# A change to a kernel

A Trainium2 kernel in raw Bass. Each change is traced through the code before it is run; then its result is given, and at the end why.

## The inputs

From the reference program:

~~~python
D_MODEL = 1024
BATCH = 1
SEQ = 1024
DEPTH = 2
DEC_BATCH = 8
DEC_SEQ = 1
PAST_LEN = 2048
PAGE_SIZE = 128
N_MIXERS = 2
N_MLA_LAYERS = (DEPTH + N_MIXERS - 1) // N_MIXERS
N_SWA_LAYERS = DEPTH // N_MIXERS
NORM_EPS = 1e-6
NEG_INF = -1e30
MLA_HEADS = 16
Q_LORA = 512
KV_LORA = 256
QK_NOPE = 128
QK_ROPE = 64
V_HEAD = 128
ROPE_THETA = 10000.0
MLA_QBLOCK = 128
MLA_WIDTH = MLA_HEADS * V_HEAD
MLA_IN = Q_LORA + KV_LORA + QK_ROPE + MLA_WIDTH
MLA_SCALE = 1.0 / math.sqrt(QK_NOPE + QK_ROPE)
SWA_HEADS = 16
SWA_KV_HEADS = 4
SWA_GROUP = SWA_HEADS // SWA_KV_HEADS
SWA_HEAD_DIM = 64
WINDOW = 128
SWA_Q = SWA_HEADS * SWA_HEAD_DIM
SWA_KV = SWA_KV_HEADS * SWA_HEAD_DIM
SWA_IN = 2 * SWA_Q + 2 * SWA_KV
SWA_SCALE = 1.0 / math.sqrt(SWA_HEAD_DIM)
kernel_name = 'hybrid_mla_swa_sink_decoder_step'
_drawn_inputs = setup_inputs
def setup_inputs(seed: int = 0) -> dict:
    key = jax.random.key(seed)
    ks = jax.random.split(key, 24)
    n_pages = PAST_LEN // PAGE_SIZE
    n_used = DEC_BATCH * n_pages
    n_phys = (5 * n_used + 3) // 4
    swa_buf = min(WINDOW, PAST_LEN)
    def nrm(k, shape, scale=1.0):
        return jax.random.normal(k, shape, jnp.float32) * scale
    def gain(k, shape):
        return 1.0 + 0.05 * jax.random.normal(k, shape, jnp.float32)
    perm = jax.random.permutation(ks[0], n_phys)
    page_table = perm[:n_used].reshape(DEC_BATCH, n_pages).astype(jnp.int32)
    return {
        'x_prompt': nrm(ks[1], (BATCH, SEQ, D_MODEL)),
        'x_sample': nrm(ks[2], (DEC_BATCH, DEC_SEQ, D_MODEL)),
        'cache_ckv': nrm(ks[3], (N_MLA_LAYERS, n_phys, PAGE_SIZE, KV_LORA)),
        'cache_kpe': nrm(ks[4], (N_MLA_LAYERS, n_phys, PAGE_SIZE, QK_ROPE)),
        'state_swa_k': nrm(ks[5], (N_SWA_LAYERS, DEC_BATCH, swa_buf, SWA_KV_HEADS, SWA_HEAD_DIM)),
        'state_swa_v': nrm(ks[6], (N_SWA_LAYERS, DEC_BATCH, swa_buf, SWA_KV_HEADS, SWA_HEAD_DIM)),
        'page_table': page_table,
        'pre_norm': gain(ks[7], (DEPTH, D_MODEL)),
        'post_norm': gain(ks[8], (DEPTH, D_MODEL)),
        'mla_w_in': nrm(ks[9], (N_MLA_LAYERS, D_MODEL, MLA_IN), D_MODEL ** -0.5),
        'mla_q_norm': gain(ks[10], (N_MLA_LAYERS, Q_LORA)),
        'mla_w_qb': nrm(ks[11], (N_MLA_LAYERS, Q_LORA, MLA_HEADS, QK_NOPE + QK_ROPE), Q_LORA ** -0.5),
        'mla_kv_norm': gain(ks[12], (N_MLA_LAYERS, KV_LORA)),
        'mla_w_uk': nrm(ks[13], (N_MLA_LAYERS, KV_LORA, MLA_HEADS, QK_NOPE), KV_LORA ** -0.5),
        'mla_w_uv': nrm(ks[14], (N_MLA_LAYERS, KV_LORA, MLA_HEADS, V_HEAD), KV_LORA ** -0.5),
        'mla_w_o': nrm(ks[15], (N_MLA_LAYERS, MLA_WIDTH, D_MODEL), MLA_WIDTH ** -0.5),
        'swa_w_in': nrm(ks[16], (N_SWA_LAYERS, D_MODEL, SWA_IN), D_MODEL ** -0.5),
        'swa_sinks': nrm(ks[17], (N_SWA_LAYERS, SWA_HEADS)),
        'swa_w_o': nrm(ks[18], (N_SWA_LAYERS, SWA_Q, D_MODEL), SWA_Q ** -0.5),
    }
def setup_inputs(seed=0):
    import zlib
    import numpy as np
    out = dict(_drawn_inputs(seed))
    spreads = {}
    factors = {}
    for name, (base, spread) in spreads.items():
        noise = np.random.default_rng([zlib.crc32(name.encode()), seed]).standard_normal(out[name].shape)
        drawn = base * np.exp(spread * noise) if base else spread * noise
        out[name] = __import__('jax').numpy.asarray(drawn.astype(out[name].dtype))
    for name, factor in factors.items():
        out[name] = (out[name] * factor).astype(out[name].dtype)
    return out
~~~

## The kernel

This version passes the check below. Parts that the changes do not touch are left out, as marked.

~~~python
from contextlib import ExitStack
import concourse.bass as bass
from concourse import mybir
P = 128
D = 1024
SEQ, DEC = 1024, 8
TOK = SEQ + DEC
NT = SEQ // P
KT = D // P
CH = TOK // 3
H = 16
QL, KVL, ROPE, NOPE = 512, 256, 64, 128
PAST, PAGE = 2048, 128
NPG = PAST // PAGE
# ... lines 15 to 19 left out
PGW = KVL + ROPE
# ... lines 21 to 26 left out
R32 = mybir.dt.float32r
# ... lines 28 to 31 left out
ds = bass.ds
def ge(eng, sem, value):
    if not isinstance(value, int) or value > 0:
        eng.wait_ge(sem, value)
def pairs(eng, n, body):
    body(0)
    if n > 1:
        with eng.Fori(1, n) as i:
            body(i)
# ... lines 41 to 69 left out
def job_matmuls(nc, w, slot, ps, bank, xh, xl, k0, start, stop):
    for k in range(KT):
        first, last = start and k == 0, stop and k == KT - 1
# ... lines 73 to 82 left out
def phase_mla_in(nc, a, g):
    ps = g.ps
    with ExitStack() as st:
        def sb(name, shape, dt=F32):
            return st.enter_context(nc.sbuf_tensor(name, shape, dt))
        def sem(name):
            return st.enter_context(nc.semaphore(name))
# ... lines 90 to 98 left out
        stat = sb("a_stat", [P, 2, 3])
        consts_in, consts_made = sem("a_consts_in"), sem("a_consts_made")
        x_in = [sem(f"a_x_in{u}") for u in range(2)]
        squared, rooted, inverted, scaled = sem("a_squared"), sem("a_rooted"), sem("a_inverted"), sem("a_scaled")
# ... lines 103 to 142 left out
        def _(act):
# ... lines 144 to 191 left out
            for c in range(6):
                ge(act, ss_done, c + 1)
                width = QL if c < 3 else KVL
# ... lines 195 to 332 left out
N_PT = sum(m + 1 for m in range(GRP))
N_BEFORE = [sum(k + 1 for k in range(m)) for m in range(GRP)]
def pt_bank(m, c):
    return 4 + (N_BEFORE[m] + c) % 2
def phase_mla_heads(nc, a, g):
    ps = g.ps
    with ExitStack() as st:
        def sb(name, shape, dt=F32):
            return st.enter_context(nc.sbuf_tensor(name, shape, dt))
        def sem(name):
            return st.enter_context(nc.semaphore(name))
# ... lines 344 to 351 left out
        prob = sb("b_prob", [P, 2, SEQ])
        pth, ptl = sb("b_pth", [P, NT * 2 * P], R32), sb("b_ptl", [P, NT * 2 * P], R32)
        ov, oh, ol = sb("b_ov", [P, 2, 2 * P]), sb("b_oh", [P, 2, 2 * P], R32), sb("b_ol", [P, 2, 2 * P], R32)
        stat = sb("b_stat", [P, 2, 4])
# ... lines 356 to 363 left out
        scored, maxed, exped, inverted, normed = (sem("b_scored"), sem("b_maxed"), sem("b_exped"),
                                                  sem("b_inverted"), sem("b_normed"))
        turned, pt_hi, pt_lo = sem("b_turned"), sem("b_pt_hi"), sem("b_pt_lo")
        mixed, gated, o_hi, o_lo = sem("b_mixed"), sem("b_gated"), sem("b_o_hi"), sem("b_o_lo")
# ... lines 368 to 388 left out
        def _(sp):
# ... lines 390 to 398 left out
            def body(i):
                for u in range(2):
                    load_gate(2 * i + u, u)
                    load(2 * i + u + 2)
# ... lines 403 to 407 left out
        def _(pool):
# ... lines 409 to 416 left out
            def cut_output(h, m):
# ... lines 418 to 420 left out
                nc.gpsimd.tensor_tensor(oh[:, v, :], ov[:, v, :], g.ones[:, 0:1].to_broadcast([P, 2 * P]),
                                        ALU.mult).then_inc(o_hi, 1)
# ... lines 423 to 443 left out
        def _(act):
            ge(act, mask_in, 16)
            nc.scalar.activation(maskr[:], mask[:], ACT.Copy).then_inc(mask_ok, 1)
            def project(h, u, j):
                what, c = PJ[j]
                n = N_PJ * h + j
                cols = slice(c * CH, (c + 1) * CH)
                if what == "qn":
                    ge(act, pj_done, n + 1)
                    if c == 2:
                        nc.scalar.activation(g.qs_nope[:, ds(h, 1), :].rearrange("p a n -> p (a n)"),
                                             ps[:, 7, CH - DEC:CH], ACT.Copy, scale=MLA_SCALE).then_inc(kept, 1)
                    nc.scalar.activation(qh[:, u, cols], ps[:, 7, 0:CH], ACT.Copy, scale=MLA_SCALE).then_inc(pj_hi, 1)
                elif what == "qr":
                    ge(act, pj_rot, 3 * h + c + 1)
                    nc.scalar.activation(qr[0:ROPE, u, cols], rot[:, 2, :], ACT.Copy, scale=MLA_SCALE).then_inc(pj_hi, 1)
                    if c == 2:
                        nc.scalar.activation(g.qs_rope[:, ds(h, 1), :].rearrange("p a n -> p (a n)"),
                                             rot[:, 2, CH - DEC:CH], ACT.Copy, scale=MLA_SCALE).then_inc(kept, 1)
# ... lines 463 to 466 left out
            def attend(h, u, what, m):
                if what == "score":
# ... lines 469 to 471 left out
                    nc.scalar.activation(prob[:, r, 0:keys],
                                         ps[:, 2 * r:2 * r + 2, :].rearrange("p b n -> p (b n)")[:, 0:keys],
                                         ACT.Exp, bias=stat[:, r, 0:1], accum_out=stat[:, r, 1:2]).then_inc(exped, 1)
                elif what == "turn":
                    ge(act, mixed, GRP * h + m)
                    for c in range(m + 1):
                        cols, n = (512 if c < m else 384), N_PT * h + N_BEFORE[m] + c
                        ge(act, turned, n + 1)
                        nc.scalar.activation(pth[:, c * 512:c * 512 + cols], ps[:, pt_bank(m, c), 0:cols], ACT.Copy).then_inc(pt_hi, 1)
            for j in range(N_PJ):
                project(0, 0, j)
            def body(i):
                for u in range(2):
                    h = 2 * i + u
                    head_steps(lambda what, m: attend(h, u, what, m), lambda j: project(h + 1, 1 - u, j))
            pairs(act, H // 2, body)
        @block.vector
        def _(dve):
            def project(h, u, j):
                what, c = PJ[j]
                n = N_PJ * h + j
                cols = slice(c * CH, (c + 1) * CH)
# ... lines 494 to 498 left out
                elif what == "qr":
                    ge(dve, pj_done, n + 1)
                    ge(dve, kept, 2 * h)
                    nc.vector.tensor_tensor(rot[:, 0, :], ps[0:ROPE, 7, 0:CH], g.cs[0:ROPE, cols], ALU.mult).then_inc(pj_mul, 1)
                    nc.vector.tensor_tensor(rot[:, 1, :], ps[ROPE:P, 7, 0:CH], g.cs[ROPE:P, cols], ALU.mult).then_inc(pj_mul, 1)
# ... lines 504 to 514 left out
            def norm(h, m):
                n, r, keys = Q_TILES * h + m, m % 2, (m + 1) * P
                ge(dve, exped, n + 1)
                nc.vector.reciprocal(stat[:, r, 2:3], stat[:, r, 1:2]).then_inc(inverted, 1)
                ge(dve, inverted, n + 1)
                nc.vector.tensor_scalar(prob[:, r, 0:keys], prob[:, r, 0:keys], stat[:, r, 2:3], None,
                                        ALU.mult).then_inc(normed, 1)
            def attend(i, u, what, m):
                h = 2 * i + u
                if what == "score":
                    n, r, keys = Q_TILES * h + m, m % 2, (m + 1) * P
                    ge(dve, scored, n + 1)
                    nc.vector.tensor_reduce(stat[:, r, 0:1],
                                            ps[:, 2 * r:2 * r + 2, :].rearrange("p b n -> p (b n)")[:, 0:keys],
                                            AX.X, ALU.max, negate=True).then_inc(maxed, 1)
# ... lines 530 to 532 left out
                elif what == "turn":
                    for c in range(m + 1):
                        cols, n = (512 if c < m else 384), N_PT * h + N_BEFORE[m] + c
# ... lines 536 to 539 left out
                else:
# ... lines 541 to 544 left out
                    nc.vector.tensor_tensor(ov[:, m % 2, :], ps[:, 6, 0:2 * P], gate[:, u, m * 2 * P:(m + 1) * 2 * P],
                                            ALU.mult).then_inc(gated, 1)
            for j in range(N_PJ):
                project(0, 0, j)
            def body(i):
                for u in range(2):
                    h = 2 * i + u
                    head_steps(lambda what, m: attend(i, u, what, m), lambda j: project(h + 1, 1 - u, j))
            pairs(dve, H // 2, body)
        @block.tensor
        def _(pe):
            def project(h, u, j):
# ... lines 557 to 573 left out
                else:
                    for t in range(4):
                        for k in range(2):
                            o = QW + 2 * P + k * P
                            cols = slice((4 * c + t) * P, (4 * c + t + 1) * P)
# ... lines 579 to 582 left out
            def attend(h, u, what, m):
# ... lines 584 to 601 left out
                elif what == "turn":
                    ge(pe, normed, Q_TILES * h + 2 * m + 2)
                    for c in range(m + 1):
                        n, bank = N_PT * h + N_BEFORE[m] + c, pt_bank(m, c)
                        ge(pe, pt_lo, n - 1)
                        for b in range(2):
                            for q in range(2):
# ... lines 609 to 611 left out
                                mm = nc.tensor.transpose(ps[:, bank, col:col + P],
                                                         prob[:, q, (2 * c + b) * P:(2 * c + b + 1) * P], g.ident[:])
                        mm.then_inc(turned, 1)
                else:
# ... lines 616 to 618 left out
                        ge(pe, pj_ready, N_PJ * (h + 1))
                    for k in range(2 * m + 2):
                        wide = 2 * P if k < 2 * m + 1 else P
                        col, v = k * 2 * P, slice(k * P, (k + 1) * P)
                        for x, (vt, pt) in enumerate(((vh, pth), (vh, ptl), (vl, pth))):
                            mm = nc.tensor.matmul(ps[:, 6, 2 * P - wide:2 * P], vt[:, u, v], pt[:, col:col + wide],
                                                  start=k == 0 and x == 0, stop=k == 2 * m + 1 and x == 2)
                    mm.then_inc(mixed, 1)
            ge(pe, mask_ok, 1)
            for j in range(N_PJ):
                project(0, 0, j)
            def body(i):
                for u in range(2):
# ... lines 632 to 637 stand in the diff
    with ExitStack() as st:
        def sb(name, shape, dt=F32):
# ... lines 640 to 710 stand in the diff
            ge(act, q_made, 1)
            for c in range(2):
                nc.scalar.activation(q_lat[:, c].rearrange("p b h -> p h b"),
                                     ps[:, 0, c * P:(c + 1) * P].rearrange("p (h b) -> p h b", b=DEC),
# ... lines 715 to 721 stand in the diff
                nc.scalar.activation(q_b[0:ROPE, u, 2, :], q_rot[:, ds(b, 1), :].rearrange("p a h -> p (a h)"),
                                     ACT.Copy).then_inc(b_copied, 1)
                nc.scalar.activation(k_b[:, u, 0:2], g.ckv_s[:, 0:2, ds(b, 1)].rearrange("p c a -> p (c a)"),
                                     ACT.Copy).then_inc(b_copied, 1)
                nc.scalar.activation(k_b[0:ROPE, u, 2:3], g.ckv_s[0:ROPE, 2, ds(b, 1)], ACT.Copy).then_inc(b_copied, 1)
                for c in range(4):
                    n, v = 4 * b + c, c % 2
# ... lines 729 to 751 stand in the diff
                    ge(dve, s_done, 5 * b + c - 1 if c > 1 else 5 * b - 3 + c)
# ... lines 753 to 805 stand in the diff
                    ge(pe, t_lat, n + 1)
                    ge(pe, t_rot, n + 1)
                    ge(pe, s_read, 5 * b + c)
                    if c == 0:
                        ge(pe, b_copied, 4 * (b + 1))
                    nc.tensor.matmul(ps[r, 6, :], q_b[:, u, 0, :], turned[:, v, 0, :], start=True, stop=False)
                    nc.tensor.matmul(ps[r, 6, :], q_b[:, u, 1, :], turned[:, v, 1, :], start=False, stop=False)
                    nc.tensor.matmul(ps[r, 6, :], q_b[0:ROPE, u, 2, :], turned[0:ROPE, v, 2, :], start=False,
                                     stop=True).then_inc(s_done, 1)
                turn(0)
                turn(1)
                score(0)
                turn(2)
                score(1)
# ... lines 820 to 857 stand in the diff
        w = Weights(nc, st, tag)
        read = st.enter_context(nc.semaphore(f"{tag}_read"))
        block = st.enter_context(nc.Block())
        @block.sync
        def _(sp):
            load_weights(nc, sp, w, a["w_tiles"], base, KT * halves)
        @block.gpsimd
        def _(pool):
            split_weights(nc, pool, w, g.ones, KT * halves)
        @block.scalar
        def _(act):
            def body(i):
                for u in range(2):
                    ge(act, w.used, halves * (2 * i + u + 1))
                    nc.scalar.activation(g.mt[:, ds(2 * i + u, 1), :].rearrange("p a (c n) -> p (a c) n", c=3),
                                         psum3(ps, u), ACT.Copy).then_inc(read, 1)
            pairs(act, KT // 2, body)
        @block.tensor
        def _(pe):
            def body(i):
                for u in range(2):
                    j = 2 * i + u
                    ge(pe, read, j - 1)
                    for s in range(halves):
                        slot = s if halves == 2 else u
                        ge(pe, w.split, halves * j + s + 1)
                        job_matmuls(nc, w, slot, ps, 3 * u, xh, xl, s * KT, s == 0, s == halves - 1).then_inc(w.used, 1)
            pairs(pe, KT // 2, body)
def phase_norms(nc, a, g, layer):
    ps, tag = g.ps, f"n{layer}"
    more = layer == 0
    with ExitStack() as st:
        def sb(name, shape, dt=F32):
            return st.enter_context(nc.sbuf_tensor(f"{tag}_{name}", shape, dt))
        def sem(name):
            return st.enter_context(nc.semaphore(f"{tag}_{name}"))
# ... lines 894 to 896 left out
        stat, stat2 = sb("stat", [P, 2, 3]), sb("stat2", [P, 2, 3])
        post_in, negated = sem("post_in"), sem("negated")
        res_in = [sem(f"res_in{u}") for u in range(2)]
        turned, squared, rooted, inverted, normed, summed = (sem("turned"), sem("squared"), sem("rooted"),
                                                             sem("inverted"), sem("normed"), sem("summed"))
# ... lines 902 to 927 left out
        if more:
            @block.gpsimd
            def _(pool):
                def body(i, u, rows):
                    t = 2 * i + u
                    ge(pool, x_hi, t + 1)
                    nc.gpsimd.tensor_tensor(g.xl[:, :, ds(t * P, rows)],
                                            x_g[:, u, :].rearrange("p (k n) -> p k n", k=KT)[:, :, 0:rows],
                                            g.xh[:, :, ds(t * P, rows)].bitcast(F32), ALU.subtract).then_inc(x_lo, 1)
                tiles(pool, body)
        @block.scalar
        def _(act):
# ... lines 940 to 947 left out
            def body(i, u, rows):
                t = 2 * i + u
                ge(act, turned, t + 1)
                nc.scalar.activation(junk[0:rows, :].rearrange("p (b n) -> p b n", b=2), ps[0:rows, 2 * u:2 * u + 2, :],
                                     ACT.Square, accum_out=stat[0:rows, u, 0:1]).then_inc(squared, 1)
                ge(act, squared, t + 1)
                ge(act, inverted, t - 1)
                nc.scalar.activation(stat[0:rows, u, 1:2], stat[0:rows, u, 0:1], ACT.Sqrt, scale=1.0 / D,
                                     bias=g.eps[0:rows]).then_inc(rooted, 1)
                store(i, u, rows)
                if more:
                    nc.scalar.activation(junk[0:rows], h1[0:rows, u, :], ACT.Square,
                                         accum_out=stat2[0:rows, u, 0:1]).then_inc(squared2, 1)
                    ge(act, squared2, t + 1)
                    ge(act, inverted2, t - 1)
                    nc.scalar.activation(stat2[0:rows, u, 1:2], stat2[0:rows, u, 0:1], ACT.Sqrt, scale=1.0 / D,
                                         bias=g.eps[0:rows]).then_inc(rooted2, 1)
                    ge(act, gained, t + 1)
                    nc.scalar.activation(g.xh[:, :, ds(t * P, rows)],
                                         x_g[:, u, :].rearrange("p (k n) -> p k n", k=KT)[:, :, 0:rows],
                                         ACT.Copy).then_inc(x_hi, 1)
# ... lines 969 to 972 left out
        def _(dve):
            ge(dve, post_in, 32 if more else 16)
            if more:
                nc.vector.tensor_scalar(g.nsinks[:], g.sinks[:], -1.0, None, ALU.mult).then_inc(negated, 1)
            def body(i, u, rows):
                t = 2 * i + u
                ge(dve, rooted, t + 1)
                nc.vector.reciprocal(stat[0:rows, u, 2:3], stat[0:rows, u, 1:2]).then_inc(inverted, 1)
                ge(dve, inverted, t + 1)
                nc.vector.scalar_tensor_tensor(out=y[0:rows, u, :].rearrange("p (b n) -> p b n", b=2),
                                               in0=ps[0:rows, 2 * u:2 * u + 2, :], scalar=stat[0:rows, u, 2:3],
                                               in1=post[0:rows].rearrange("p (b n) -> p b n", b=2),
                                               op0=ALU.mult, op1=ALU.mult).then_inc(normed, 1)
                ge(dve, normed, t + 1)
                ge(dve, res_in[u], 16 * (i + 1))
                ge(dve, stored[u], 16 * i)
                nc.vector.tensor_tensor(h1[0:rows, u, :], y[0:rows, u, :], res[0:rows, u, :], ALU.add).then_inc(summed, 1)
                if more:
                    ge(dve, rooted2, t + 1)
                    nc.vector.reciprocal(stat2[0:rows, u, 2:3], stat2[0:rows, u, 1:2]).then_inc(inverted2, 1)
                    ge(dve, inverted2, t + 1)
                    ge(dve, turned2, t - 1)
                    nc.vector.tensor_scalar(x_s[0:rows, u, :], h1[0:rows, u, :], stat2[0:rows, u, 2:3], None,
                                            ALU.mult).then_inc(scaled, 1)
                    ge(dve, turned2, t + 1)
                    ge(dve, x_lo, t - 1)
                    nc.vector.tensor_tensor(x_g[:, u, :].rearrange("p (k n) -> p k n", k=KT)[:, :, 0:rows],
                                            ps[:, 4 + 2 * u:6 + 2 * u, :].rearrange("p b (k n) -> p (b k) n", k=4)[:, :, 0:rows],
                                            g.gains[:, KT:2 * KT].unsqueeze(2).to_broadcast([P, KT, rows]),
                                            ALU.mult).then_inc(gained, 1)
# ... lines 1003 to 1024 left out
def phase_swa_in(nc, a, g):
    ps = g.ps
    NQ = 8
    with ExitStack() as st:
        def sb(name, shape, dt=F32):
            return st.enter_context(nc.sbuf_tensor(name, shape, dt))
        def sem(name):
            return st.enter_context(nc.semaphore(name))
# ... lines 1033 to 1035 left out
        hi, read, kept, zeroed = sem("f_hi"), sem("f_read"), sem("f_kept"), sem("f_zeroed")
# ... lines 1037 to 1047 left out
        def _(act):
            def query(i):
                for u in range(2):
# ... lines 1051 to 1053 left out
                    nc.scalar.activation(g.q_s[:, ds(j, 1), :].rearrange("p a n -> p (a n)"),
                                         ps[:, 3 * u + 2, CH - DEC:CH], ACT.Copy, scale=SWA_SCALE).then_inc(kept, 1)
                    nc.scalar.activation(chunks(q_h[:, u, :]), psum3(ps, u), ACT.Copy, scale=SWA_SCALE).then_inc(hi, 1)
# ... lines 1057 to 1115 left out
def phase_swa_attention(nc, a, g):
    ps = g.ps
# ... lines 1118 to 1120 left out
    with ExitStack() as st:
        def sb(name, shape, dt=F32):
            return st.enter_context(nc.sbuf_tensor(name, shape, dt))
        def sem(name):
            return st.enter_context(nc.semaphore(name))
# ... lines 1126 to 1130 left out
        prob = sb("s_prob", [P, 2, D])
# ... lines 1132 to 1134 left out
        stat = sb("s_stat", [P, 2, 4, 4])
# ... lines 1136 to 1141 left out
        scored, maxed, sunk, exped = sem("s_scored"), sem("s_maxed"), sem("s_sunk"), sem("s_exped")
        summed, inverted, normed = sem("s_summed"), sem("s_inverted"), sem("s_normed")
        turned, pt_hi, pt_lo, mixed, gated = (sem("s_turned"), sem("s_pt_hi"), sem("s_pt_lo"), sem("s_mixed"), sem("s_gated"))
# ... lines 1145 to 1228 left out
        def _(dve):
# ... lines 1230 to 1243 left out
            def tail(r, n):
                gp, ab, half = UNITS[n]
                unit, v, b = NU * r + n, n % 2, ab * 64
                ge(dve, pt_hi, unit + 1)
                nc.vector.tensor_tensor(ptl[:].rearrange("p (b n) -> p b n", b=2), ps[:, 4:6, :],
                                        pth[:].rearrange("p (b n) -> p b n", b=2).bitcast(F32), ALU.subtract).then_inc(pt_lo, 1)
                ge(dve, mixed, unit + 1)
                if ab == 0 and half == 0:
                    ge(dve, y_lo, 2 * r + gp - 1)
                nc.vector.tensor_tensor(ov[b:b + 64, gp, half * 512:(half + 1) * 512], ps[b:b + 64, 6 + v, :],
                                        gate[b:b + 64, gp, half * 512:(half + 1) * 512], ALU.mult).then_inc(gated, 1)
# ... lines 1255 to 1279 left out
        def _(pe):
# ... lines 1281 to 1316 left out
            def turn_and_mix(r, n):
# ... lines 1318 to 1334 left out
                mm.then_inc(mixed, 1)
# ... lines 1336 to 1342 left out
def phase_swa_samples(nc, a, g):
    ps = g.ps
    with ExitStack() as st:
        def sb(name, shape, dt=F32):
            return st.enter_context(nc.sbuf_tensor(name, shape, dt))
        def sem(name):
            return st.enter_context(nc.semaphore(name))
        ks, vs = sb("t_ks", [P, DEC, 256]), sb("t_vs", [P, DEC, 256])
        kst = sb("t_kst", [P, DEC, 2, P])
        sc_t, sc, pt = sb("t_sc_t", [P, P]), sb("t_sc", [P, P]), sb("t_pt", [P, P])
        bias = sb("t_bias", [P, P])
        sink = sb("t_sink", [P, 1])
        stat = sb("t_stat", [P, 6])
# ... lines 1356 to 1359 left out
        chain, exped, p_turned, p_copied, mixed, gated, y_hi, y_lo = (sem(n) for n in (
# ... lines 1361 to 1376 left out
        def _(act):
# ... lines 1378 to 1387 left out
            nc.scalar.activation(stat[:, 2:3], stat[:, 0:1], ACT.Exp, bias=sink[:]).then_inc(exped, 1)
            ge(act, p_turned, 1)
            nc.scalar.activation(pt[:], ps[:, 6, 0:P], ACT.Copy).then_inc(p_copied, 1)
            ge(act, gated, 2)
            nc.scalar.activation(g.xh[:, :, SEQ:TOK], ov[:], ACT.Copy).then_inc(y_hi, 1)
        @block.vector
        def _(dve):
# ... lines 1395 to 1398 left out
            nc.vector.tensor_reduce(stat[:, 5:6], sc[:], AX.X, ALU.max, negate=True).then_inc(chain, 1)
            ge(dve, chain, 1)
            nc.vector.tensor_scalar(stat[:, 4:5], sink[:], -1.0, None, ALU.mult).then_inc(biased, 1)
            ge(dve, biased, 2)
            nc.vector.tensor_tensor(stat[:, 0:1], stat[:, 5:6], stat[:, 4:5], ALU.min).then_inc(chain, 1)
            ge(dve, exped, 1)
            nc.vector.tensor_tensor(stat[:, 1:2], stat[:, 1:2], stat[:, 2:3], ALU.add).then_inc(chain, 1)
            ge(dve, chain, 3)
            nc.vector.reciprocal(stat[:, 3:4], stat[:, 1:2]).then_inc(chain, 1)
            ge(dve, chain, 4)
            nc.vector.tensor_scalar(sc[:], sc[:], stat[:, 3:4], None, ALU.mult).then_inc(chain, 1)
            ge(dve, mixed, 1)
            for ab in range(2):
                r = slice(ab * 64, ab * 64 + 64)
                nc.vector.tensor_tensor(ov[r], ps[r, 7, 0:P].rearrange("p (b q e) -> p q b e", b=DEC, e=2)[:, :, :, ab],
                                        g.sgate_s[r], ALU.mult).then_inc(gated, 1)
            ge(dve, y_hi, 1)
            nc.vector.tensor_tensor(g.xl[:, :, SEQ:TOK], ov[:], g.xh[:, :, SEQ:TOK].bitcast(F32), ALU.subtract).then_inc(y_lo, 1)
        @block.tensor
        def _(pe):
# ... lines 1419 to 1433 left out
            pe.drain().then_inc(scored, 1)
            ge(pe, s_copied, 2)
            nc.tensor.transpose(ps[:, 0, 0:P], sc_t[:], g.ident[:]).then_inc(s_turned, 1)
            ge(pe, chain, 5)
            nc.tensor.transpose(ps[:, 6, 0:P], sc[:], g.ident[:]).then_inc(p_turned, 1)
# ... lines 1439 to 1444 left out
            mm.then_inc(mixed, 1)
# ... lines 1446 to 1452 left out
def program(nc, a):
    g = Globals()
    with ExitStack() as ctx:
        g.o_out = [ctx.enter_context(nc.semaphore(f"o_out{u}")) for u in range(2)]
        g.xo_in = ctx.enter_context(nc.semaphore("xo_in"))
        first_sem = min(nc.free_semaphores)
        def sb(st, name, shape, dt=F32):
            return st.enter_context(nc.sbuf_tensor(name, shape, dt))
        def scratch(name, shape, dt=F32):
            return nc.dram_tensor(name, shape, dt, kind="Internal").ap()
        g.ps = ctx.enter_context(nc.psum_tensor("ps", [P, 8, 512], F32))
        g.gate_dram = scratch("gate_scratch", [H, P, SEQ])
        g.oh_dram, g.ol_dram = scratch("oh_scratch", [H, P, SEQ]), scratch("ol_scratch", [H, P, SEQ])
        g.h1_dram = scratch("h1_scratch", [TOK, D])
# ... lines 1467 to 1469 left out
        g.ident, g.identr, g.ones = sb(ctx, "ident", [P, P]), sb(ctx, "identr", [P, P], R32), sb(ctx, "ones", [P, P])
        g.eps = sb(ctx, "eps", [P, 1])
        g.gains = sb(ctx, "gains", [P, 22])
        with ExitStack() as layer:
            g.gate_s = sb(layer, "gate_s", [P, H, DEC])
            g.qs_nope = sb(layer, "qs_nope", [P, H + 1, DEC])
            g.qs_rope = sb(layer, "qs_rope", [ROPE, H + 1, DEC])
            g.ckv_s = sb(layer, "ckv_s", [P, 3, DEC])
            with ExitStack() as st:
                g.cs = sb(st, "cs", [P, TOK])
                over = nc.sbuf_base
                g.cqh, g.cql = sb(st, "cqh", [P, 4, TOK], R32), sb(st, "cql", [P, 4, TOK], R32)
                g.cq_alias = nc.alloc_sbuf_tensor_at("cq_alias", [P, 8 * TOK], F32, offset=over)
                g.ckvh, g.ckvl = sb(st, "ckvh", [P, 2, SEQ], R32), sb(st, "ckvl", [P, 2, SEQ], R32)
                g.krh = sb(st, "krh", [P, SEQ], R32)
                g.krl = sb(st, "krl", [ROPE, SEQ], R32)
                phase_mla_in(nc, a, g)
# ... lines 1487 to 1494 stand in the diff
            g.k_h, g.k_l = sb(layer, "k_h", [P, 2, P + SEQ], R32), sb(layer, "k_l", [P, 2, P + SEQ], R32)
            g.kT, g.vT = sb(layer, "kT", [P, 2, TOK]), sb(layer, "vT", [P, 2, TOK])
            g.q_s, g.sgate_s = sb(layer, "q_s", [P, 8, DEC]), sb(layer, "sgate_s", [P, 8, DEC])
            g.sinks, g.nsinks = sb(layer, "sinks", [P, H]), sb(layer, "nsinks", [P, H])
            g.xh, g.xl = sb(layer, "xh", [P, KT, TOK], R32), sb(layer, "xl", [P, KT, TOK], R32)
            phase_norms(nc, a, g, 0)
            phase_swa_in(nc, a, g)
            phase_swa_attention(nc, a, g)
            phase_swa_samples(nc, a, g)
            phase_out(nc, a, g, "h", B_SO, g.xh, g.xl, 1)
            phase_norms(nc, a, g, 1)
_OUTS = [("y_prompt", (1, SEQ, D)), ("y_sample", (DEC, 1, D)), ("new_ckv_prompt", (1, 1, SEQ, KVL)),
         ("new_kpe_prompt", (1, 1, SEQ, ROPE)), ("new_ckv_sample", (1, DEC, 1, KVL)),
         ("new_kpe_sample", (1, DEC, 1, ROPE)), ("new_swa_k_prompt", (1, 1, P, 4, 64)),
         ("new_swa_v_prompt", (1, 1, P, 4, 64)), ("new_swa_k_sample", (1, DEC, P, 4, 64)),
         ("new_swa_v_sample", (1, DEC, P, 4, 64))]
def layouts(np, x):
    def tiles(w):
        rows, cols = w.shape
        return w.reshape(rows // D, KT, P, cols // P, P).transpose(3, 0, 2, 1, 4).reshape(-1, P, D)
# ... lines 1515 to 1521 left out
    cols = (heads[:, None] * 64 + np.arange(64)[None, :]).reshape(-1)
# ... lines 1523 to 1575 left out
~~~

## The check

Each version is built for the chip and then run in the instruction-level simulator with its race detector on. The run must end, and the outputs must be finite and agree with the reference within bounds. A version can fail by a data race, a semaphore race, a deadlock, NaN or inf, wrong values, a read of memory that it has not written, or a refusal by the build. The simulator fills memory that was never written with NaN and refuses most reads of bytes that still belong to an earlier tile. The race detector takes semaphore waits and drains, with what follows from them, as order. Queue order serves between TensorE's matmuls and transposes, except in the row-tile case below; on another engine it does not order a compute instruction's write after an earlier compute instruction's read, whatever the distance. It also counts as data races, when nothing orders them, two engines on one PSUM bank and 32-partition quadrant, reads included; two matmuls from different row tiles of one tiling mode into one bank and quadrant; and two Pool instructions in which different Q7 cores both read or both write the same 16 partitions, the cores being counted from each operand's start partition. A wait on an engine's compute instruction covers its earlier compute instructions. Most reads of SBUF or PSUM bytes last written under another tensor's name are refused, padding included.

## Change 1, to the kernel above

~~~diff
--- before.py
+++ after.py
@@ -632,6 +632,8 @@
                     h = 2 * i + u
                     head_steps(lambda what, m: attend(h, u, what, m), lambda j: project(h + 1, 1 - u, j))
             pairs(pe, H // 2, body)
+SLOTS = 4
+SELF = (NPG + 1) * H
 def phase_mla_samples(nc, a, g):
     ps = g.ps
     SW = PAST + 1
@@ -640,71 +642,70 @@
             return st.enter_context(nc.sbuf_tensor(name, shape, dt))
         def sem(name):
             return st.enter_context(nc.semaphore(name))
+        over = nc.sbuf_base
+        pages = sb("c_pages", [P, SLOTS, NPG, PGW])
+        xo_l = nc.alloc_sbuf_tensor_at("c_xo_l", [P, H, TOK], R32, offset=over)
         table = sb("c_table", [1, DEC * NPG], I32)
-        pages = sb("c_pages", [P, 2, NPG, PGW])
         turned = sb("c_turned", [P, 2, 3, 512])
         prob = sb("c_prob", [48, SW + 3])
         pt = sb("c_pt", [P, (NPG + 1) * H])
-        wk = sb("c_wk", [P, 2, KVL])
+        wk = sb("c_wk", [P, H, KVL])
         q_lat = sb("c_q_lat", [P, 2, DEC, H])
         q_rot = sb("c_q_rot", [ROPE, DEC, H])
         q_b, k_b = sb("c_q_b", [P, 2, 3, H]), sb("c_k_b", [P, 2, 3])
-        o_lat = sb("c_o_lat", [P, DEC, 2, H])
+        o_rows = sb("c_o_rows", [48, DEC // 2, KVL])
+        o_lat = sb("c_o_lat", [P, DEC // 2, 2, 3, H])
         o_s = sb("c_o_s", [P, H, DEC])
         stat = sb("c_stat", [48, 4])
-        new_row = sb("c_new_row", [1, 2, KVL])
+        new_row = sb("c_new_row", [1, SLOTS, KVL])
         table_in, xo_in = sem("c_table_in"), g.xo_in
-        page_in = [sem(f"c_page_in{u}") for u in range(2)]
-        wk_in = [sem(f"c_wk_in{u}") for u in range(2)]
-        wk_used = sem("c_wk_used")
+        page_in = [sem(f"c_page_in{s}") for s in range(SLOTS)]
+        wk_in = sem("c_wk_in")
+        cleared, rows_turned, lat_kept = sem("c_cleared"), sem("c_rows_turned"), sem("c_lat_kept")
         q_made, q_kept = sem("c_q_made"), sem("c_q_kept")
         b_copied = sem("c_b_copied")
         t_done, t_lat, t_rot = sem("c_t_done"), sem("c_t_lat"), sem("c_t_rot")
         s_done, s_read = sem("c_s_done"), sem("c_s_read")
-        maxed, exped, inverted, normed = sem("c_maxed"), sem("c_exped"), sem("c_inverted"), sem("c_normed")
+        maxed, exped, inverted = sem("c_maxed"), sem("c_exped"), sem("c_inverted")
         p_turned, p_copied, mixed, o_kept, tail_begun = (sem("c_p_turned"), sem("c_p_copied"), sem("c_mixed"),
                                                        sem("c_o_kept"), sem("c_tail_begun"))
         out_made, out_gated, out_hi, out_lo = sem("c_out_made"), sem("c_out_gated"), sem("c_out_hi"), sem("c_out_lo")
         block = st.enter_context(nc.Block())
         def order(eng, lead, tail):
-            lead(0, 0, 0)
-            def body(i):
-                lead(i, 2 * i + 1, 1)
-                tail(i, 2 * i, 0)
-                lead(i + 1, 2 * i + 2, 0)
-                tail(i, 2 * i + 1, 1)
-            pairs(eng, DEC // 2 - 1, body)
-            last = DEC // 2 - 1
-            lead(last, DEC - 1, 1)
-            tail(last, DEC - 2, 0)
-            tail(last, DEC - 1, 1)
+            def body(j):
+                lead(j, SLOTS * j, 0)
+                for s in range(1, SLOTS):
+                    lead(j, SLOTS * j + s, s)
+                    tail(j, SLOTS * j + s - 1, s - 1)
+                tail(j, SLOTS * j + SLOTS - 1, SLOTS - 1)
+            pairs(eng, DEC // SLOTS, body)
         @block.sync
         def _(sp):
             nc.sync.dma_start(table[:], a["page_table"].rearrange("(o b) n -> o (b n)", o=1)).then_inc(table_in, 16)
-            def load_wk(name, n, h):
-                ge(sp, wk_used, n - 1)
-                nc.sync.dma_start(wk[:, n % 2, :], a[name][h]).then_inc(wk_in[n % 2], 16)
-            for h in range(H):
-                load_wk("w_uk_turned", h, h)
+            nc.sync.dma_start(wk[:], a["w_uk_turned"].rearrange("h p k -> p h k")).then_inc(wk_in, 16)
             ge(sp, table_in, 16)
-            def load_pages(b, u):
-                ge(sp, mixed, b - 1)
-                nc.sync.dma_start(new_row[:, u, :], a["new_ckv_sample"][0, ds(b, 1), 0, :]).then_inc(page_in[u], 16)
+            def load_pages(b, s):
+                ge(sp, mixed, b - SLOTS + 1)
+                nc.sync.dma_start(new_row[:, s, :], a["new_ckv_sample"][0, ds(b, 1), 0, :]).then_inc(page_in[s], 16)
                 for n in range(NPG):
                     page = nc.sync.value_load(table[0:1, ds(b * NPG + n, 1)], min_val=0,
                                               max_val=a["cache_ckv"].shape[1] - 1)
-                    nc.sync.dma_start(pages[:, u, n, 0:KVL], a["cache_ckv"][0, ds(page, 1)].rearrange("a p c -> (a p) c")
-                                      ).then_inc(page_in[u], 16)
-                    nc.sync.dma_start(pages[:, u, n, KVL:PGW], a["cache_kpe"][0, ds(page, 1)].rearrange("a p c -> (a p) c")
-                                      ).then_inc(page_in[u], 16)
-            pairs(sp, DEC // 2, lambda i: [load_pages(2 * i + u, u) for u in range(2)])
-            for h in range(H):
-                load_wk("w_uv_heads", H + h, h)
+                    nc.sync.dma_start(pages[:, s, n, 0:KVL], a["cache_ckv"][0, ds(page, 1)].rearrange("a p c -> (a p) c")
+                                      ).then_inc(page_in[s], 16)
+                    nc.sync.dma_start(pages[:, s, n, KVL:PGW], a["cache_kpe"][0, ds(page, 1)].rearrange("a p c -> (a p) c")
+                                      ).then_inc(page_in[s], 16)
+            pairs(sp, DEC // SLOTS, lambda j: [load_pages(SLOTS * j + s, s) for s in range(SLOTS)])
+            ge(sp, q_made, 1)
+            nc.sync.dma_start(wk[:], a["w_uv_heads"].rearrange("h p k -> p h k")).then_inc(wk_in, 16)
         @block.gpsimd
         def _(pool):
+            nc.gpsimd.memset(o_rows[:], 0.0).then_inc(cleared, 1)
+            ge(pool, page_in[SLOTS - 1], 16 * (2 * NPG + 1))
             for h in range(H):
                 nc.gpsimd.dma_start(g.xo_h[:, h, 0:SEQ].bitcast(F32), g.oh_dram[h]).then_inc(xo_in, 16)
-                nc.gpsimd.dma_start(g.xo_l[:, h, 0:SEQ].bitcast(F32), g.ol_dram[h]).then_inc(xo_in, 16)
+            for h in range(H):
+                ge(pool, mixed, DEC - SLOTS + 1 + ((h + 1) * TOK - 1) // (NPG * PGW))
+                nc.gpsimd.dma_start(xo_l[:, h, 0:SEQ].bitcast(F32), g.ol_dram[h]).then_inc(xo_in, 16)
             ge(pool, xo_in, 16 * 2 * H)
         @block.scalar
         def _(act):
@@ -715,7 +716,8 @@
                                      ACT.Copy).then_inc(q_kept, 1)
             nc.scalar.activation(q_rot[:].rearrange("p b h -> p h b"), g.qs_rope[:, 0:H, :], ACT.Copy).then_inc(q_kept, 1)
             ge(act, q_kept, 3)
-            def lead(i, b, u):
+            def lead(j, b, s):
+                u = s % 2
                 ge(act, s_done, 5 * (b - 1))
                 nc.scalar.activation(q_b[:, u, 0:2, :], q_lat[:, :, ds(b, 1), :].rearrange("p c a h -> p c (a h)"),
                                      ACT.Copy).then_inc(b_copied, 1)
@@ -729,23 +731,35 @@
                     ge(act, t_done, n + 1)
                     ge(act, s_done, 5 * b + c - 1 if c > 1 else 5 * b - 3 + c)
                     nc.scalar.activation(turned[:, v, 0:2, :], ps[:, 3 * v:3 * v + 2, :], ACT.Copy).then_inc(t_lat, 1)
-            def tail(i, b, u):
+                    if c == 1 and s > 0:
+                        softmax(b - 1, 1 - u)
+            def softmax(b, u):
                 r = slice(32 * u, 32 * u + H)
                 ge(act, maxed, b + 1)
                 nc.scalar.activation(prob[r, 0:SW], prob[r, 0:SW], ACT.Exp, bias=stat[r, 0:1],
                                      accum_out=stat[r, 1:2]).then_inc(exped, 1)
+            def tail(j, b, s):
+                r = slice(32 * (s % 2), 32 * (s % 2) + H)
+                if s == SLOTS - 1:
+                    softmax(b, s % 2)
                 ge(act, p_turned, b + 1)
-                nc.scalar.activation(pt[:, 0:NPG * H], ps[:, 7, H:(NPG + 1) * H], ACT.Copy).then_inc(p_copied, 1)
-                nc.scalar.activation(pt[0:1, NPG * H:], ps[0:1, 7, (NPG + 1) * H:(NPG + 2) * H], ACT.Copy).then_inc(p_copied, 1)
+                nc.scalar.activation(pt[:, 0:NPG * H], ps[:, 7, 0:NPG * H], ACT.Copy).then_inc(p_copied, 1)
+                nc.scalar.activation(pt[0:1, NPG * H:], ps[0:1, 7, NPG * H:(NPG + 1) * H], ACT.Copy).then_inc(p_copied, 1)
+                ge(act, cleared, 1)
+                ge(act, inverted, b + 1)
                 ge(act, mixed, b + 1)
-                nc.scalar.activation(o_lat[:, ds(b, 1), :, :].rearrange("p a c h -> p (a c h)"),
-                                     ps[:, 7, 0:2 * H], ACT.Copy).then_inc(o_kept, 1)
+                nc.scalar.activation(o_rows[r, ds(SLOTS // 2 * j + s // 2, 1), :].rearrange("p a k -> p (a k)"),
+                                     ps[r, 7, KVL:2 * KVL], ACT.Copy, scale=stat[r, 2:3]).then_inc(o_kept, 1)
             order(act, lead, tail)
+            ge(act, rows_turned, 1)
+            nc.scalar.activation(o_lat[:].rearrange("p i c v h -> p (i c v h)"), ps[:, 1, 0:DEC * 48],
+                                 ACT.Copy).then_inc(lat_kept, 1)
             ge(act, out_gated, 1)
             nc.scalar.activation(g.xo_h[:, :, SEQ:TOK], o_s[:], ACT.Copy).then_inc(out_hi, 1)
         @block.vector
         def _(dve):
-            def lead(i, b, u):
+            def lead(j, b, s):
+                u = s % 2
                 for c in range(4):
                     n, v = 4 * b + c, c % 2
                     ge(dve, t_done, n + 1)
@@ -753,53 +767,64 @@
                     nc.vector.tensor_copy(turned[0:ROPE, v, 2, :], ps[0:ROPE, 3 * v + 2, :]).then_inc(t_rot, 1)
                     if c > 0:
                         scores(b, u, c - 1)
+                    if c == 0 and s > 0:
+                        greatest(b - 1, 1 - u)
+                    if c == 2 and s > 0:
+                        invert(b - 1, 1 - u)
                 scores(b, u, 3)
                 ge(dve, s_done, 5 * b + 5)
-                nc.vector.tensor_copy(prob[32 * u:32 * u + H, PAST:SW], ps[32 * u:32 * u + H, 7, 0:1]).then_inc(s_read, 1)
+                nc.vector.tensor_copy(prob[32 * u:32 * u + H, PAST:SW], ps[32 * u:32 * u + H, 7, SELF:SELF + 1]).then_inc(s_read, 1)
             def scores(b, u, c):
                 ge(dve, s_done, 5 * b + c + 1)
                 if c == 0:
                     ge(dve, p_turned, b - 1)
                 nc.vector.tensor_copy(prob[32 * u:32 * u + H, c * 512:(c + 1) * 512],
                                       ps[32 * u:32 * u + H, 6, :]).then_inc(s_read, 1)
-            def tail(i, b, u):
+            def greatest(b, u):
                 r = slice(32 * u, 32 * u + H)
                 ge(dve, s_read, 5 * (b + 1))
+                ge(dve, exped, b - 1)
                 nc.vector.tensor_reduce(stat[r, 0:1], prob[r, 0:SW], AX.X, ALU.max, negate=True).then_inc(maxed, 1)
+            def invert(b, u):
+                r = slice(32 * u, 32 * u + H)
                 ge(dve, exped, b + 1)
+                ge(dve, o_kept, b - 1)
                 nc.vector.reciprocal(stat[r, 2:3], stat[r, 1:2]).then_inc(inverted, 1)
-                ge(dve, inverted, b + 1)
-                nc.vector.tensor_scalar(prob[r, 0:SW], prob[r, 0:SW], stat[r, 2:3], None, ALU.mult).then_inc(normed, 1)
+            def tail(j, b, s):
+                if s == SLOTS - 1:
+                    greatest(b, s % 2)
+                    invert(b, s % 2)
             order(dve, lead, tail)
             ge(dve, out_made, 1)
             nc.vector.tensor_tensor(o_s[:], ps[:, 0, 0:P].rearrange("p (h b) -> p h b", b=DEC), g.gate_s[:],
                                     ALU.mult).then_inc(out_gated, 1)
             ge(dve, out_hi, 1)
-            nc.vector.tensor_tensor(g.xo_l[:, :, SEQ:TOK], o_s[:], g.xo_h[:, :, SEQ:TOK].bitcast(F32),
+            ge(dve, mixed, DEC)
+            nc.vector.tensor_tensor(xo_l[:, :, SEQ:TOK], o_s[:], g.xo_h[:, :, SEQ:TOK].bitcast(F32),
                                     ALU.subtract).then_inc(out_lo, 1)
         @block.tensor
         def _(pe):
+            ge(pe, wk_in, 16)
             for h in range(H):
-                ge(pe, wk_in[h % 2], 16 * (h // 2 + 1))
                 for c in range(2):
-                    mm = nc.tensor.matmul(ps[:, 0, c * P + h * DEC:c * P + (h + 1) * DEC], wk[:, h % 2, c * P:(c + 1) * P],
+                    mm = nc.tensor.matmul(ps[:, 0, c * P + h * DEC:c * P + (h + 1) * DEC], wk[:, h, c * P:(c + 1) * P],
                                           g.qs_nope[:, h, :], start=True, stop=True)
-                mm.then_inc(wk_used, 1)
-            pe.drain().then_inc(q_made, 1)
+            mm.then_inc(q_made, 1)
             ge(pe, q_kept, 3)
-            def lead(i, b, u):
+            def lead(j, b, s):
+                u = s % 2
                 r = slice(32 * u, 32 * u + H)
                 def turn(c):
                     n, v = 4 * b + c, c % 2
                     ge(pe, t_lat, n - 1)
                     ge(pe, t_rot, n - 1)
                     if c == 0:
-                        ge(pe, page_in[u], 16 * (2 * NPG + 1) * (i + 1))
+                        ge(pe, page_in[s], 16 * (2 * NPG + 1) * (j + 1))
                     for k in range(4):
                         for f in range(3):
                             width = P if f < 2 else ROPE
                             mm = nc.tensor.transpose(ps[0:width, 3 * v + f, k * P:(k + 1) * P],
-                                                     pages[:, u, 4 * c + k, f * P:f * P + width], g.ident[:])
+                                                     pages[:, s, 4 * c + k, f * P:f * P + width], g.ident[:])
                     mm.then_inc(t_done, 1)
                 def score(c):
                     n, v = 4 * b + c, c % 2
@@ -820,38 +845,40 @@
                 turn(3)
                 score(2)
                 score(3)
-                ge(pe, o_kept, b - 1)
-                nc.tensor.matmul(ps[r, 7, 0:1], q_b[:, u, 0, :], k_b[:, u, 0:1], start=True, stop=False)
-                nc.tensor.matmul(ps[r, 7, 0:1], q_b[:, u, 1, :], k_b[:, u, 1:2], start=False, stop=False)
-                nc.tensor.matmul(ps[r, 7, 0:1], q_b[0:ROPE, u, 2, :], k_b[0:ROPE, u, 2:3], start=False,
+                ge(pe, o_kept, b - 1 if s else b)
+                nc.tensor.matmul(ps[r, 7, SELF:SELF + 1], q_b[:, u, 0, :], k_b[:, u, 0:1], start=True, stop=False)
+                nc.tensor.matmul(ps[r, 7, SELF:SELF + 1], q_b[:, u, 1, :], k_b[:, u, 1:2], start=False, stop=False)
+                nc.tensor.matmul(ps[r, 7, SELF:SELF + 1], q_b[0:ROPE, u, 2, :], k_b[0:ROPE, u, 2:3], start=False,
                                  stop=True).then_inc(s_done, 1)
-            def tail(i, b, u):
-                r = slice(32 * u, 32 * u + H)
-                ge(pe, normed, b + 1)
+            def tail(j, b, s):
+                r = slice(32 * (s % 2), 32 * (s % 2) + H)
+                ge(pe, exped, b + 1)
+                ge(pe, o_kept, b)
+                ge(pe, s_read, 5 * (b + 2) if s < SLOTS - 1 else 5 * (b + 1))
                 pe.sem_inc(tail_begun, 1)
                 for n in range(NPG):
-                    nc.tensor.transpose(ps[:, 7, (n + 1) * H:(n + 2) * H], prob[r, n * PAGE:(n + 1) * PAGE], g.ident[r, r])
-                nc.tensor.transpose(ps[0:1, 7, (NPG + 1) * H:(NPG + 2) * H], prob[r, PAST:SW],
-                                    g.ident[r, r]).then_inc(p_turned, 1)
+                    nc.tensor.transpose(ps[:, 7, n * H:(n + 1) * H], prob[r, n * PAGE:(n + 1) * PAGE], g.ident[r, r])
+                nc.tensor.transpose(ps[0:1, 7, NPG * H:(NPG + 1) * H], prob[r, PAST:SW], g.ident[r, r]).then_inc(p_turned, 1)
                 ge(pe, p_copied, 2 * (b + 1))
-                for c in range(2):
-                    cols = slice(c * P, (c + 1) * P)
-                    for n in range(NPG):
-                        nc.tensor.matmul(ps[:, 7, c * H:(c + 1) * H], pages[:, u, n, cols], pt[:, n * H:(n + 1) * H],
-                                         start=n == 0, stop=False)
-                    mm = nc.tensor.matmul(ps[:, 7, c * H:(c + 1) * H], new_row[:, u, cols], pt[0:1, NPG * H:],
-                                          start=False, stop=True)
-                mm.then_inc(mixed, 1)
+                for n in range(NPG):
+                    nc.tensor.matmul(ps[r, 7, KVL:2 * KVL], pt[:, n * H:(n + 1) * H], pages[:, s, n, 0:KVL],
+                                     start=n == 0, stop=False)
+                nc.tensor.matmul(ps[r, 7, KVL:2 * KVL], pt[0:1, NPG * H:], new_row[:, s, :], start=False,
+                                 stop=True).then_inc(mixed, 1)
             order(pe, lead, tail)
             ge(pe, o_kept, DEC)
+            for i in range(DEC // 2):
+                for c in range(2):
+                    n = 2 * i + c
+                    mm = nc.tensor.transpose(ps[:, 1, n * 48:(n + 1) * 48], o_rows[:, i, c * P:(c + 1) * P], g.ident[0:48, 0:48])
+            mm.then_inc(rows_turned, 1)
+            ge(pe, lat_kept, 1)
+            ge(pe, wk_in, 32)
             for h in range(H):
-                n = H + h
-                ge(pe, wk_in[n % 2], 16 * (n // 2 + 1))
                 for c in range(2):
-                    mm = nc.tensor.matmul(ps[:, 0, h * DEC:(h + 1) * DEC], wk[:, n % 2, c * P:(c + 1) * P],
-                                          o_lat[:, :, c, h], start=c == 0, stop=c == 1)
-                mm.then_inc(wk_used, 1)
-            pe.drain().then_inc(out_made, 1)
+                    mm = nc.tensor.matmul(ps[:, 0, h * DEC:(h + 1) * DEC], wk[:, h, c * P:(c + 1) * P],
+                                          o_lat[:, :, c, 0:3:2, h], start=c == 0, stop=c == 1)
+            mm.then_inc(out_made, 1)
 def phase_out(nc, a, g, tag, base, xh, xl, halves):
     ps = g.ps
     with ExitStack() as st:
@@ -1487,8 +1514,9 @@
                 phase_mla_heads(nc, a, g)
             g.mt = nc.alloc_sbuf_tensor_at("mt", [P, KT, TOK], F32, offset=(nc.sbuf_usable_end - KT * TOK * 4) // 64 * 64)
             with ExitStack() as st:
-                g.xo_h, g.xo_l = sb(st, "xo_h", [P, H, TOK], R32), sb(st, "xo_l", [P, H, TOK], R32)
+                g.xo_h = sb(st, "xo_h", [P, H, TOK], R32)
                 phase_mla_samples(nc, a, g)
+                g.xo_l = sb(st, "xo_l", [P, H, TOK], R32)
                 phase_out(nc, a, g, "d", B_MO, g.xo_h, g.xo_l, 2)
         clear_semaphores(nc, first_sem)
         with ExitStack() as layer:
~~~

### Trace

1. The hunks in order.
- Constants: `SLOTS = 4`, `SELF = 17 * 16 = 272`.
- Buffers: `pages` grows to [128, 4, 16, 320] fp32; `c_xo_l` [128, 16, 1032] R32 is placed at `over`, on top of it; `wk` holds all 16 heads; `o_rows` [48, 4, 256] is new; `o_lat` becomes [128, 4, 2, 3, 16]. `wk_used` and `normed` go; `cleared`, `rows_turned`, `lat_kept` come.
- `order`: two trips of four samples.
- SP: one `wk` load per weight, pages into slot `s`.
- Pool: memset of `o_rows`; `ol_dram` loads into `xo_l` behind `mixed`.
- ACT: `softmax` moves into `lead`; `tail` scales `ps[r, 7, 256:512]` into `o_rows`; bank 1 is copied to `o_lat`.
- DVE: `greatest` and `invert` move into `lead`; normalising `prob` goes.
- PE: self score at column 272 of bank 7, new `tail` waits, mix operands swapped, transposes into bank 1, drains removed.
- `program`: `g.xo_l`, tensor name "xo_l", is allocated after `phase_mla_samples` returns.

2. Space, bytes per partition. `pages` grows 40960 to 81920; `wk` 2048 to 16384; `o_rows` adds 4096; `o_lat` 1024 to 1536; `new_row` 2048 to 4096. Growth is 61952, and the 66048 of `xo_l` no longer stand beside the phase, so the peak falls by about 4096. `c_xo_l` at 66048 bytes lies inside the 81920 of `pages`.

3. SP. Can a slot be overwritten early? `ge(sp, mixed, b - SLOTS + 1)`: b=0..3 give at most 0; b=4 needs `mixed` 1, the mix of sample 0 in slot 0; b=7 needs 4, slot 3. PE waits `page_in[s]` at 16·33·(j+1) = 528, then 1056, matching 33 DMAs per load. The second batch is issued only after PE passed 528. The second `wk` load waits `q_made` 1, on the last matmul; the Trainium skill (PSUM — Partial Sum Buffer) states that matmuls complete in program order, so dropping the drain loses nothing. `wk_in` 16 and 32 are thereby separated.

4. Pool aliasing. Head h ends at element (h+1)·1032−1; a slot holds 5120 elements. h=0: slot 0, wait `mixed` 5, sample 4 done. h=4: 5159 // 5120 = 1, wait 6. h=9: 10319 gives 2, wait 7. h=14: 15479 gives 3, wait 8. h=15: 16511 gives 3, wait 8. Each overwrite follows the last reader of the highest slot touched. DVE's write of columns 1024:1032 waits `mixed` 8. The 32 DMAs meet `xo_in` 512.

5. Deadlock test, s within a trip. PE runs lead0, lead1, tail0, lead2, tail1, lead3, tail2, tail3.
- PE tail(0) needs `exped` 1: ACT's softmax(0) in lead(1) at c=1 needs `maxed` 1, from DVE lead(1) at c=0, which needs `s_read` 5, its own earlier copies.
- `s_read` 10 is reached at the end of DVE lead(1), after `s_done` 10 from PE lead(1).
- DVE `invert(0)` at c=2 needs `exped` 1; ACT reaches it after `t_done` 6 and `s_done` 3, both earlier.
- PE lead(2) needs `o_kept` 1: ACT tail(0) needs `p_turned` 1, `inverted` 1, `mixed` 1, all ahead of PE lead(2).
- tail(3): `greatest(3)` needs `exped` 2, then softmax(3), then PE tail(3) with `o_kept` 3 and `s_read` 20.
- lead(4), s=0, needs `o_kept` 4 from ACT tail(3). Sample 7 repeats the pattern with `s_read` 40, `o_kept` 7, `exped` 8.
No cycle appears.

6. Bank 7 between engines. Do two engines meet there?
- PE self score of b (s>0) waits `o_kept` b−1. The last ACT read issued is tail(b−2), covered; ACT tail(b−1) needs `p_turned` b, which PE gives later.
- DVE's read of column 272 for b+1 against PE tail(b): `s_read` 5(b+2) covers it. For s=3 the value 5(b+1) covers sample b's read.
- That DVE read against ACT tail(b−1): `s_done` 5(b+1)+5 follows `o_kept` b on PE. Against ACT tail(b): that follows `p_turned`, after `s_read`.
- The mix writes columns 256:512 over the transposed columns 256:272 after `p_copied` 2(b+1), and over column 272 after `s_read`.
- Row tiles: tail(0) transposes read rows 0:16, tail(1) rows 32:48; `ge(pe, o_kept, b)` separates them through ACT. The third self-score matmul reads rows 0:64 and the tail's transposes rows 32u; for u=1 these are different tiling modes and `s_read` stands between them.

7. `stat` and `prob`. `greatest(b)` overwrites `stat[r, 0:1]` after `exped` b−1, softmax(b−2). The accumulator `stat[r, 1:2]` of softmax(b) follows `maxed` b+1, which comes after `invert(b−2)` on DVE and so covers it. `invert(b)` waits `o_kept` b−1, the ACT read of `stat[r, 2:3]` for b−2. `prob` rows are rewritten after `p_turned` b−1. `pt` of tail(b) follows `p_turned` b+1, later on PE than the mix of b−1.

8. Output path. `o_rows` is zeroed, and ACT waits `cleared`, so rows 16:32 are written before the transposes. Index 2j + s//2 with rows 32(s%2) gives b = 2i + u. Eight transposes fill bank 1 columns 0:384; `o_lat[:, :, c, 0:3:2, h]` picks v=0 and v=2, eight columns in order of b. The page matmuls of the mix have K=128, M=16, N=256, and the scale pointer sits on the same partitions `r`. `lat_kept` and `wk_in` 32 precede the last matmuls.

9. Who writes `g.xo_l` under its name? `phase_out` reads `g.xo_l`, tensor "xo_l", through `job_matmuls(..., xh, xl, ...)`. It is allocated after the phase's stack closes, right behind `xo_h`, so it sits at `over`: same address, same shape. The writers are `nc.gpsimd.dma_start(xo_l[:, h, 0:SEQ]...)` and `nc.vector.tensor_tensor(xo_l[:, :, SEQ:TOK], ...)`, where the local `xo_l` is `alloc_sbuf_tensor_at("c_xo_l", ...)`. Both former writes to `g.xo_l` are removed, and the printed `phase_out` only reads `xl`. The values would be right on silicon, but the last writer's name is "c_xo_l" and the reader's is "xo_l". The check refuses most reads of bytes last written under another tensor's name. The matmul lines inside `job_matmuls` (73 to 82) are left out; `xl` is passed to them as the low half of the input. Within the samples phase the aliasing runs the legal way: `c_xo_l` is only written over `c_pages`, and `c_pages` is not read afterwards, by step 4.

10. Weighing. Steps 3 to 8 close the new waits without a race or cycle, and space shrinks. A missed race in the reordered samples phase, or a build refusal of an operand, would come earlier but none is shown by the printed lines. The fault of step 9 holds on every schedule: the first matmul of phase "d" that takes `xl` should be refused as a read of bytes belonging to another tensor.

Verdict before the run: it reads memory that it has not written, or goes out of bounds (chance of passing: 10 in 100).

### Result

The version read memory that it had not written, or went out of bounds.

~~~text
RuntimeError: Attempt to read data for sbuf tensor xo_l (id: 72) accessed memory that's potentially conflicting with
  - c_xo_l_4603 (line 647, 
~~~

## Trying a fix

Step 9 found this: the reader `xo_l` (id: 72) is the tensor allocated in `program`, and the conflicting `c_xo_l_4603` is the phase's alias. The message is cut after "line 647". `phase_out` needs the written handle, with its bytes still reserved.

~~~diff
--- before.py
+++ after.py
@@ -645,5 +645,5 @@
         over = nc.sbuf_base
         pages = sb("c_pages", [P, SLOTS, NPG, PGW])
-        xo_l = nc.alloc_sbuf_tensor_at("c_xo_l", [P, H, TOK], R32, offset=over)
+        xo_l = g.xo_l = nc.alloc_sbuf_tensor_at("c_xo_l", [P, H, TOK], R32, offset=over)
         table = sb("c_table", [1, DEC * NPG], I32)
         turned = sb("c_turned", [P, 2, 3, 512])
@@ -1517,5 +1517,5 @@
                 g.xo_h = sb(st, "xo_h", [P, H, TOK], R32)
                 phase_mla_samples(nc, a, g)
-                g.xo_l = sb(st, "xo_l", [P, H, TOK], R32)
+                sb(st, "xo_l", [P, H, TOK], R32)
                 phase_out(nc, a, g, "d", B_MO, g.xo_h, g.xo_l, 2)
         clear_semaphores(nc, first_sem)
~~~

Writers and reader now share the tensor `c_xo_l`, so the refused read has one name on both sides. The bare `sb(st, "xo_l", ...)` is never accessed; it keeps the 66048 bytes at `over` away from the buffers of `phase_out`, and space totals stay as they were. The risk is a race or wrong value that the refused read hid; steps 3 to 8 speak against one. Chance of passing: 86 in 100.

The patched version passed the check.

The run confirms that the refused read was the only fault the check meets here, under its simulator and race detector; a chip run was not made. The patch adds no wait and moves no buffer. The program does the same as before, on the same bytes, so the patch only quiets a check that objects to the names. It gives up no part of the change: the room under `pages` is still shared and no overlap is lost.

## Why change 1 failed

The rule comes from the check's statement: most reads of SBUF or PSUM bytes last written under another tensor's name are refused, whatever the address and however well the accesses are ordered. Before the change, `program` allocated `g.xo_l` once, ahead of `phase_mla_samples`, and the Pool loads, the DVE subtraction and `phase_out` all used that tensor.

Both tensors are allocated directly behind `xo_h` with one shape, so the code points to the same bytes and only the checker objects; the program was not run on a chip.

The trace in hindsight. Step 9 decided it, with the right cause. It rested on the left-out matmul lines of `job_matmuls` and said so; the message confirms that "xo_l" is read. Its claim of one address rested on the order of the allocations, which the reported overlap supports. The doubts of step 10, a build refusal or an earlier race in the samples phase, are settled for the simulator: the patched version keeps every wait of steps 3 to 8 and passes. The trace named no second fault, and the run showed none.

To carry over. When a change aliases a buffer with `alloc_sbuf_tensor_at` and later code reads those bytes, check that their last writer and the reader use the same tensor, not two tensors at one address. Here it was enough to hand the alias itself to the later phase, and to reserve its room separately so that the later phase's buffers stay off it.
